# A change to a kernel

A Trainium2 kernel in raw Bass. Each change is traced through the code before it is run; then its result is given, and at the end why.

## The inputs

From the reference program:

~~~python
D_MODEL = 2048
BATCH = 1
SEQ = 256
DEPTH = 1
N_MEM = 256
NORM_EPS = 1e-6
SSD_WIDTH = D_MODEL // 2
SSD_HEAD_DIM = 64
SSD_HEADS = SSD_WIDTH // SSD_HEAD_DIM
SSD_GROUPS = 2
SSD_HEADS_PER_GROUP = SSD_HEADS // SSD_GROUPS
SSD_STATE = 128
SSD_CONV = 4
SSD_CHUNK = 128
SSD_CONV_DIM = SSD_WIDTH + 2 * SSD_GROUPS * SSD_STATE
SSD_IN = SSD_WIDTH + SSD_CONV_DIM + SSD_HEADS
RWKV_WIDTH = D_MODEL - SSD_WIDTH
RWKV_HEAD_DIM = 64
RWKV_HEADS = RWKV_WIDTH // RWKV_HEAD_DIM
RWKV_DECAY_RANK = 96
RWKV_AAA_RANK = 96
RWKV_GATE_RANK = 256
RWKV_IN = 3 * RWKV_WIDTH + RWKV_DECAY_RANK + RWKV_AAA_RANK + RWKV_GATE_RANK
RWKV_LN_EPS = 64e-5
MIX_WIDTH = SSD_WIDTH + RWKV_WIDTH
D_IN = SSD_IN + RWKV_IN
XATTN_HEADS = 4
XATTN_HEAD_DIM = D_MODEL // XATTN_HEADS
D_FF = 4 * D_MODEL
GRID_W = 64
CTX_LEN = 256
D_MIX = D_MODEL
HEAD_DIM = 128
NA_WIDTH = D_MIX // 2
NA_HEADS = NA_WIDTH // HEAD_DIM
NA_KH = 8
NA_KW = 16
FN_WIDTH = D_MIX // 4
FN_GROUPS = 4
HY_ORDER = 2
HY_BANDS = 16
def setup_inputs(seed=0):
    out = dict(first_inputs(seed))
    for name, value in second_inputs(seed + 1).items():
        if name != "x":
            out[name + "_2"] = value
    return out
def setup_inputs(seed=0):
    import zlib
    import numpy as np
    out = dict(_drawn_inputs(seed))
    spreads = {}
    factors = {'norm_mix_g': 2.709,
     'ssd_conv_b': 6.753,
     'ssd_norm_g': 4.999,
     'rwkv_w2': 7.308,
     'rwkv_a0': 4.184,
     'rwkv_k_k': 4.581,
     'rwkv_k_a': 3.123,
     'rwkv_ln_w': 8.0,
     'rwkv_ln_b': 8.0,
     'norm_x_g': 8.0,
     'norm_mem_g': 8.0,
     'norm_ffn_g': 3.398,
     'final_norm_g': 2.852,
     'norm1_g_2': 8.0,
     'norm2_g_2': 21.844,
     'na_rpb_2': 64.0,
     'hy_conv_b_2': 40.078,
     'hy_b1_2': 7.274,
     'hy_b2_2': 8.0,
     'hy_freq_2': 8.0,
     'hy_bias_2': 8.0,
     'mix_norm_g_2': 35.392,
     'ffn_conv_b_2': 24.304,
     'final_norm_g_2': 20.679}
    for name, (base, spread) in spreads.items():
        noise = np.random.default_rng([zlib.crc32(name.encode()), seed]).standard_normal(out[name].shape)
        drawn = base * np.exp(spread * noise) if base else spread * noise
        out[name] = jnp.asarray(drawn.astype(out[name].dtype))
    for name, factor in factors.items():
        out[name] = (out[name] * factor).astype(out[name].dtype)
    return out
~~~

## The kernel

This version passes the check below. Parts that the changes do not touch are left out, as marked.

~~~python
from contextlib import ExitStack
from itertools import accumulate, islice
import concourse.bass as bass
from concourse import mybir
F32 = mybir.dt.float32
F32R = mybir.dt.float32r
ACT = mybir.ActivationFunctionType
ALU = mybir.AluOpType
AX_X = mybir.AxisListType.X
ADD, SUB, MUL, MAX, MIN = ALU.add, ALU.subtract, ALU.mult, ALU.max, ALU.min
P = 128
T = 256
# ... lines 13 to 29 left out
COLS = [("norm_mix_g", 16), ("conv_w", 48), ("conv_b", 12), ("ssd_g", 8), ("ssd_d", 8), ("dt_bias", 1),
# ... lines 31 to 35 left out
MATS = ["ident", "ones", "bones"]
MATS1 = ["cm", "l1", "t1", "t2", "t4", "t8", "t16", "t32", "strict", "incl"]
def offsets(items):
    out, at = {}, 0
# ... lines 40 to 46 left out
    def up(self, *points):
        self.n += self.by
        for point in points:
            self.points[point] = self.n
        return self.sem, self.by
    def at(self, *point):
        return self.sem, self.points.get(point[0] if len(point) == 1 else point, self.by)
# ... lines 54 to 133 left out
def bc(ap, axis, shape):
    return ap.unsqueeze(axis).to_broadcast(shape)
def build(nc, A_, out):
    top = ExitStack()
    with top:
# ... lines 139 to 142 left out
        def landing(name):
            return count(name, 16)
        def scope(side="left"):
            st = ExitStack()
            return st, lambda name, shape, dt=F32: st.enter_context(nc.sbuf_tensor(name, shape, dt, side=side))
        base, new = scope()
        PSUM = top.enter_context(nc.psum_tensor("psum", [P, 8, 512], F32))
        landing_places, place = scope()
        WRAW = [place(f"wraw{i}", [P, CS]) for i in range(NR)]
        landing_places.close()
        WLO = [new(f"wlo{i}", [P, CS], F32R) for i in range(NR)]
        WHI = [new(f"whi{i}", [P, CS], F32R) for i in range(NH)]
        off, npk = offsets(COLS)
        PK = new("pk", [P, npk])
        MT = new("mats", [P, len(MATS) * P])
        MOD = new("mod", [P, 96, 2])
        GS = new("gs", [P, 3, 16])
        SF = new("sf", [P, 31, 2])
        CB = new("comb", [P, 2])
        ident, ones, bones = (MT[:, i * P:(i + 1) * P] for i in range(3))
        s1, new = scope()
        HX = new("h1", [P, 16, 2 * T], F32R)
        HH, HL = HX[:, :, 0:T], HX[:, :, T:2 * T]
        sm, new = scope()
        M1 = new("m1", [P, len(MATS1) * P + 2 * T])
        m1 = {n: M1[:, i * P:(i + 1) * P] for i, n in enumerate(MATS1)}
        rm128 = M1[:, len(MATS1) * P:len(MATS1) * P + T]
        RS2 = rm128
        rm64 = M1[:, len(MATS1) * P + T:len(MATS1) * P + 2 * T]
        YS = new("ys", [P, 8, T])
        RC2 = new("rc2", [P, 4])
        MO0 = new("mo_0", [P, CN])
# ... lines 175 to 181 stand in the diff
        TM1 = new("tm1", [P, 8, T])
        sx.close()
        sp, new = scope()
        HF = new("hf", [P, 2, 2048])
        SPEC0 = new("spec", [P, 2, 2, 2, 512])
        DF0 = new("dft0", [P, 2, 2, T])
        ZT = new("zt", [33, T])
        FW1 = new("hw1", [33, 64])
        FW2 = new("hw2", [64, 64])
        FW3 = new("hw3", [64, 2048])
        WN = new("win", [P, 2, 2, 512])
        HD = new("hd", [64, 3, T])
        sp.close()
        rk, new = scope("right")
# ... lines 196 to 202 stand in the diff
        CBM = new("cbm", [P, 4, P])
        E = new("e", [P, 16, P])
        XD = new("xd", [P, 2, 1024])
        BM = new("bm", [P, 2, P])
        ST = new("st", [P, 2, 512])
        YK = new("yk", [P, 2, 1024])
# ... lines 209 to 214 stand in the diff
        TM2 = new("tm2", [P, 8, T])
        sx.close()
        sx, new = scope("right")
        new("still_used", [P, 16, T])
        MX = new("mem0", [P, 16, T])
        sx.close()
        sx, new = scope()
        LD, RT = (new(n, [P, 4, T]) for n in ("rld", "rrt"))
        BT, KT, VT, AT = (new(n, [P, 2, 512]) for n in ("rbt", "rkt", "rvt", "rat"))
        CC, IC, KK = (new(n, [P, 4, T]) for n in ("rc", "ric", "rkk"))
        LA, MB, MK, XI = (new(n, [P, 2, 512]) for n in ("rla", "rmb", "rmk", "rxt"))
        SR, EP = (new(n, [P, 2, T]) for n in ("rs", "rep"))
        TW = new("rtw", [96, T])
        PCE = new("rpce", [P, 4, 4])
        OK = new("romka", [P, 8])
        X4 = new("rx4", [P, 4, 512])
        STG = new("stage", [P, 2, 512])
        RING = [t.rearrange("p (a t) -> p a t", t=T) for t in (VT[:, 0, :], VT[:, 1, :], AT[:, 0, :])]
        SQR, RN, KM = (t[:, :, :].rearrange("p a n -> p (a n)").rearrange("p (j t) -> p j t", t=T) for t in (LA, MB, MK))
        B2, K2R = SQR, KM
        G2 = CC[:, :, :].rearrange("p a t -> p (a t)").rearrange("p (k n) -> p k n", k=2)
        M1C = M1[:, 0:len(MATS1) * P].rearrange("p (i t) -> p i t", t=P)
        mask = {n: M1C[:, i, 0:64] for i, n in enumerate(["eye"] + MATS1[1:])}
        sx.close()
        sm.close()
        rk.close()
        xt, new = scope("right")
        XT = new("xt", [P, 16, T])
        r0, new = scope("right")
        GX = new("g", [P, 16, 2 * T], F32R)
        GH, GL = GX[:, :, 0:T], GX[:, :, T:2 * T]
        s4, new = scope()
        TM = new("tm4", [P, 8, T])
        ACC = new("acc4", [P, T])
        AC2 = new("acc4b", [P, T])
# ... lines 250 to 252 left out
        s5, new = scope()
# ... lines 254 to 258 left out
        r1, new = scope("right")
        CH = new("chi", [P, 16, T], F32R)
        CL = new("clo", [P, 16, T], F32R)
        s5, new = scope()
# ... lines 263 to 268 left out
        kv, new = scope()
        K2 = new("k2", [P, 8, 512])
        V2 = new("v2", [P, 4, 1024])
        s6, new = scope()
# ... lines 273 to 281 left out
        s7, new = scope()
# ... lines 283 to 288 left out
        s8, new = scope()
# ... lines 290 to 293 left out
        s6.close()
        kv.close()
        AB = K2[:, 0:4, :].rearrange("p a n -> p (a n)").rearrange("p (q g t) -> p q g t", q=2, t=T)
        ZK, Q1 = K2[:, 4:6, :], K2[:, 6:8, :]
        YF = V2[:, 0:2, :].rearrange("p a (c n) -> p a c n", c=2)
        Q3 = V2[:, 2, :].rearrange("p (c n) -> p c n", c=2)
        s4, new = scope()
        TMA = new("tma", [P, 8, T])
        ACA = new("acca", [P, T])
        SQA = new("sqa", [P, 2, T])
        RSA = new("rsa", [P, 2, T])
        FX = new("h2", [P, 11, 2 * T], F32R)
        FH, FL = FX[:, :, 0:T], FX[:, :, T:2 * T]
        GA = new("ga", [P, 11, T])
        GP = new("gp", [P, 4, T + 2])
        CV = new("cv", [P, 2, T])
        UB = new("ub", [P, 4, T])
        KXD = nc.dram_tensor("kx_scratch", (P, 16, T), F32).ap()
        VXD = nc.dram_tensor("vx_scratch", (P, 2, 2048), F32).ap()
        SPD = nc.dram_tensor("spec_scratch", (P, 4096), F32).ap()
        def col(name, j=0, rows=P):
            return PK[0:rows, off[name] + j:off[name] + j + 1]
        def cols_of(name, j, n):
            return PK[:, off[name] + j:off[name] + j + n]
        w_in = [landing(f"chunk{i}") for i in range(NR)]
        hi, lo, mm = count("hi"), count("lo"), count("mm")
        ev_a, ev_v = count("evac_act"), count("evac_dve")
        ada = Stage(count, "ada")
# ... lines 322 to 328 stand in the diff
        d_xt, d_kx, d_cx, d_ms, d_df, d_fc, d_sp, d_out = (landing(n) for n in ("xt", "kx", "cx", "ms", "df", "fc", "sp", "out"))
        d_bi = [landing("bi0"), landing("bi1")]
        fills = count("fills")
        chunks, blocks_made, plain, summed = [], [], set(), {}
        def chunk(w, k0, k, m, c0, n):
            chunks.append((A_[w][(k0 + k) * P:(k0 + k + m) * P, c0:c0 + n].rearrange("(k p) n -> p k n", p=P), m, n))
            return len(chunks) - 1, k, m
        def plan(name, w, k0, kt, spans, by, together=1):
            PL[name] = []
            for group in [spans[:together]] + [[span] for span in spans[together:]]:
                ck = min(CS // group[0][1], 4)
                ids = [[] for _ in group]
                for (c0, n), mine in zip(group, ids):
                    PL[name].append((len(blocks_made), c0, n, mine))
                    blocks_made.append(by)
                for k in range(0, kt, ck):
                    m = min(ck, kt - k)
                    for (c0, n), mine in zip(group, ids):
                        mine.append(chunk(w, k0, k, m, c0, n))
                        yield
        def in_order(blocks):
            return sorted((i, bi, ci, g, n, k0, m, ids) for bi, (g, c0, n, ids) in enumerate(blocks)
                          for ci, (i, k0, m) in enumerate(ids))
        def cols(a, b, step=CN):
            return [(c, min(step, b - c)) for c in range(a, b, step)]
        def plan_ada(name, a, b):
            PL[name] = []
            for n in range(a, b):
# ... lines 357 to 517 left out
        def gemm_tok_p(e, blocks, lhs, need):
            for bi, (g, c0, n, ids) in enumerate(blocks):
                for i, k0, m in ids:
# ... lines 521 to 526 left out
                    for r, (XH, XL, sl) in enumerate(lhs):
                        o = tok_tile(g, r, n)
                        for kk in range(m):
                            k = k0 + kk
                            last = i == ids[-1][0] and kk == m - 1
                            e.matmul(o, XH[:, k, sl], w_hi[:, kk, 0:n], start=k == 0 and r * n % 512 == 0, stop=False,
                                     skip_group_check=True)
                            e.matmul(o, XL[:, k, sl], w_hi[:, kk, 0:n], start=False, stop=False, skip_group_check=True)
                            x = e.matmul(o, XH[:, k, sl], w_lo[:, kk, 0:n], start=False, stop=last, skip_group_check=True)
# ... lines 536 to 556 left out
        def ada_first_a(e):
            for g in range(4):
                e.dma_start(X0[:, 4 * g:4 * g + 4, :], A_["x"][:, 4 * g:4 * g + 4, :]).then_inc(*d_x0[g].up("all"))
            e.dma_start(MT[:, :], A_["mats"]).then_inc(*d_mt.up("all"))
            sf = SF[:, :, :].rearrange("p k m -> p m k")
            e.wait_ge(*d_pk.at("all"))
            e.activation(sf[:, 0, 0:16], cols_of("c", 0, 16), ACT.Silu)
            e.activation(sf[:, 1, 0:16], cols_of("c_ctx", 0, 16), ACT.Silu).then_inc(*ada.a.up("sf"))
        def ada_first_v(e):
            e.wait_ge(*d_mt.at("all"))
            e.reduce_max(CB[:, :], ident.rearrange("p (c r) -> p r c", r=32)[:, 0:2, :], AX_X).then_inc(*ada.v.up("comb"))
# ... lines 568 to 609 left out
        def modulation_v(e, n):
            e.wait_ge(*ada.p.at("mod", n))
            e.tensor_tensor(MOD[:, 4 * n:4 * n + 4, :], PSUM[:, ada_bank(n), 0:8].rearrange("p (n c) -> p n c", c=2),
                            bc(cols_of("ada_b", 4 * n, 4), 2, [P, 4, 2]), ADD).then_inc(*ada.v.up(("mod", n)))
# ... lines 614 to 743 left out
        def normed_v(e, s, src, tmp, rs, H, L, gain, shift):
# ... lines 745 to 748 left out
            for g in range(4):
# ... lines 750 to 752 left out
                if shift:
                    x = e.tensor_tensor(t, src[:, 4 * g:4 * g + 4, :], bc(rs, 1, [P, 4, T]), MUL)
# ... lines 755 to 805 left out
        def x_high(e, g):
            e.wait_ge(*d_x0[g].at("all"))
# ... lines 808 to 815 left out
        def mem_landed(e):
            e.wait_ge(*d_mem.at("all"))
# ... lines 818 to 827 left out
        def load_filters(e):
            e.dma_start(ZT[:, :], A_["zt"]).then_inc(*d_h1.up())
            e.dma_start(FW1[:, :], A_["hy_w1"]).then_inc(*d_h1.up())
            e.dma_start(FW2[:, :], A_["hy_w2"]).then_inc(*d_h1.up("all"))
            e.dma_start(FW3[:, :], A_["hy_w3"]).then_inc(*d_h3.up())
            e.dma_start(WN[:, :, :, :].rearrange("p a b t -> p (a b t)"), A_["win"]).then_inc(*d_h3.up("all"))
            e.dma_start(DF0[:, :, :, :].rearrange("p a b t -> p (a b t)"), A_["dft"][:, 0:1024]).then_inc(*d_df0.up("all"))
        def spectrum_g(e):
# ... lines 836 to 840 left out
            e.dma_start(SPD, SPEC0[:, :, :, :, :].rearrange("p a b c n -> p (a b c n)")).then_inc(*d_spec.up("all"))
        def spectrum_p(e):
            d = [HD[:, i, :] for i in range(3)]
            yield
            for layer, (wt, rhs) in enumerate(((FW1, ZT[:, :]), (FW2, d[2]))):
                if layer == 0:
                    e.wait_ge(*d_h1.at("all"))
# ... lines 848 to 853 left out
            e.wait_ge(*d_h3.at("all"))
# ... lines 855 to 862 left out
            e.wait_ge(*d_df0.at("all"))
# ... lines 864 to 876 left out
        def spectrum_v(e):
            d = [HD[:, i, :] for i in range(3)]
            yield
            for layer, bias in enumerate(("hy_b1", "hy_b2")):
                e.wait_ge(*spt.p.at("layer", layer))
                e.tensor_scalar(d[0], PSUM[0:64, 6 + layer, 0:T], col(bias, rows=64), col("hy_freq", rows=64), ADD,
# ... lines 883 to 905 left out
                yield
                yield
        def spectrum_a(e):
            d = [HD[:, i, :] for i in range(3)]
            yield
            for layer in range(2):
                e.wait_ge(*spt.v.at("turned", layer))
                if layer:
                    e.wait_ge(*spt.p.at("layer", 1))
                e.activation(d[2], d[0], ACT.Sin).then_inc(*spt.a.up(("sin", layer)))
                yield
            for n in range(4):
                yield
            for o in range(2):
                yield
                for ri in range(2):
                    for f in range(2):
                        e.wait_ge(*spt.p.at("spec", o, ri, f))
                        x = e.activation(SPEC0[:, o, ri, f, :], PSUM[:, 4 + 2 * ri + f, :], ACT.Copy)
                    x.then_inc(*spt.a.up(("spec", o, ri)))
                    yield
        def ssd_evac_v(e, g, q, t, what):
            e.wait_ge(*mm.at("tile", g, q))
            if t == 0:
                e.wait_ge(*fn.v.at("rs"))
            ps = tile_of(g, q)
            if t < 8:
                x = e.tensor_tensor(ZZ[:, t, :], ps, RS1[:, :], MUL)
# ... lines 934 to 940 stand in the diff
                e.wait_ge(*ev_v.at("ssd", t))
                e.activation(ZZ[:, t, :], ZZ[:, t, :], ACT.Silu).then_inc(*ssd.a.up(("gate", t)))
        def rwkv_evac_v(e, g, q, t, what):
            e.wait_ge(*mm.at("tile", g, q))
            if t == 0:
                e.wait_ge(*fills.at("zpad"))
            e.tensor_tensor(U(t), tile_of(g, q), RS1[:, :], MUL).then_inc(*ev_v.up((what, g), ("rwkv", t)))
        CONV = [8, 9, 10, 11] + list(range(8))
        def ssd_v(e):
            e.wait_ge(*ev_v.at("ssd", 20))
            e.wait_ge(*fills.at("xpad"))
            for n, j in enumerate(CONV):
                b = AC[:, j % 2, :]
                if n > 1:
                    e.wait_ge(*ssd.a.at("xs", n - 2))
                e.tensor_scalar(b, XB[:, j, 3:T + 3], col("conv_w", 36 + j), None, MUL).then_inc(*ssd.v.up())
                for i in (2, 1, 0):
                    e.wait_ge(*ssd.v.now())
                    e.scalar_tensor_tensor(b, XB[:, j, i:i + T], col("conv_w", 12 * i + j), b, MUL, ADD).then_inc(*ssd.v.up(("conv", n)))
                yield
            d = [DT[0:16, i, :] for i in range(4)]
            e.tensor_scalar(d[0], d[0], col("dt_bias", rows=16), None, ADD).then_inc(*ssd.v.up())
            e.wait_ge(*ssd.v.now())
            e.scalar_tensor_tensor(d[1], d[0], -1.0, d[0], MUL, MAX).then_inc(*ssd.v.up("abs"))
            yield
            yield
            e.wait_ge(*ssd.a.at("ln"))
            e.scalar_tensor_tensor(d[0], d[0], 0.0, d[1], MAX, ADD).then_inc(*ssd.v.up())
            e.wait_ge(*ssd.v.now())
            e.tensor_scalar(d[3], d[0], d[2][:, 0:1], -1.0, MUL, MUL).then_inc(*ssd.v.up())
            e.wait_ge(*ssd.v.now())
            e.wait_ge(*d_m1.at("all"))
# ... lines 973 to 983 stand in the diff
                e.wait_ge(*ssd.p.at("xt", c))
                if c == 0:
                    e.wait_ge(*ssd.v.at("cst"))
                e.tensor_tensor(XD[:, c, :].rearrange("p (h d) -> p h d", d=64),
                                PSUM[:, 4 + 2 * c:6 + 2 * c, :].rearrange("p b (h d) -> p (b h) d", d=64),
                                bc(DTT[:, c, :], 2, [P, 16, 64]), MUL).then_inc(*ssd.v.up(("xd", c)))
                yield
            for c in range(2):
                csb = PSUM[:, 4:8, :].rearrange("p b (h l) -> p (b h) l", l=P)
                e.wait_ge(*ssd.p.at("csb", c))
                if c == 0:
                    e.tensor_tensor(DE[:, 0, :], csb[:, :, 127], CST[:, 0, :], SUB).then_inc(*ssd.v.up("de"))
                else:
                    e.wait_ge(*ssd.p.at("yd", 0))
                for b in range(4, 8):
                    h4 = slice(4 * b - 16, 4 * b - 12)
                    e.tensor_tensor(E[:, h4, :], csb[:, h4, :], bc(CST[:, c, h4], 2, [P, 4, P]), SUB).then_inc(*ssd.v.up(("seg", c, b)))
                    e.wait_ge(*ssd.v.now())
                    e.tensor_scalar(E[:, h4, :], E[:, h4, :], 0.0, None, MIN).then_inc(*ssd.v.up(("neg", c, b)))
                    yield
                for q in range(4):
                    e.wait_ge(*ssd.a.at("exp", c, 4 + q))
                    e.tensor_tensor(E[:, 4 * q:4 * q + 4, :], E[:, 4 * q:4 * q + 4, :], bc(CBM[:, 2 * c + q // 2, :], 1, [P, 4, P]),
                                    MUL).then_inc(*ssd.v.up(("el", c, q)))
                    if q % 2:
                        yield
                if c == 0:
                    e.wait_ge(*ssd.a.at("de"))
                    e.tensor_tensor(XE.rearrange("p (h d) -> p h d", d=64), XD[:, 0, :].rearrange("p (h d) -> p h d", d=64),
                                    bc(DE[:, 0, :], 2, [P, 16, 64]), MUL).then_inc(*ssd.v.up("xe"))
# ... lines 1014 to 1035 stand in the diff
                                MUL).then_inc(*ssd.v.up(("gated", g)))
                yield
            yield
            for g in range(2):
                yield
                e.wait_ge(*ssd.a.at("rg", g))
                e.reciprocal(RGS[:, g, :], RGS[:, g, :]).then_inc(*ssd.v.up())
                e.wait_ge(*ssd.v.now())
                for j in range(4 * g, 4 * g + 4):
# ... lines 1045 to 1050 stand in the diff
                e.activation(XB[:, j, 3:T + 3], AC[:, j % 2, :], ACT.Silu, bias=col("conv_b", j)).then_inc(*ssd.a.up(("xs", n)))
                yield
            d = [DT[0:16, i, :] for i in range(4)]
            e.activation(d[2][:, 0:1], col("a_log", rows=16), ACT.Exp)
            e.wait_ge(*ssd.v.at("abs"))
            e.activation(d[1], d[1], ACT.Exp, scale=-1.0).then_inc(*ssd.a.up())
            yield
            e.wait_ge(*ssd.a.now())
# ... lines 1059 to 1064 stand in the diff
            yield
            yield
# ... lines 1067 to 1074 stand in the diff
                    e.activation(E[:, h4, :], E[:, h4, :], ACT.Exp).then_inc(*ssd.a.up(("exp", c, b)))
                    yield
                yield
                yield
                if c == 0:
                    yield
                    for g in range(2):
                        e.wait_ge(*ssd.p.at("st", g))
                        e.activation(ST[:, g, :], PSUM[:, 4 + g, :], ACT.Copy).then_inc(*ssd.a.up(("st", g)))
                yield
                if c == 0:
                    e.wait_ge(*ssd.p.at("yd", 0))
                    e.activation(YK[:, 0, :], PSUM[:, 6:8, :].rearrange("p b n -> p (b n)"), ACT.Copy).then_inc(*ssd.a.up("yk"))
                yield
            yield
            for g in range(2):
                e.wait_ge(*ssd.v.at("gated", g))
                e.activation(ZZ[:, 4 * g:4 * g + 4, :], YS[:, 4 * g:4 * g + 4, :], ACT.Square).then_inc(*ssd.a.up(("zsq", g)))
                yield
            for g in range(2):
                e.wait_ge(*ssd.p.at("ss", g))
                e.activation(RGS[:, g, :], PSUM[:, 4 + g, 0:T], ACT.Sqrt, bias=col("eps6"), scale=1.0 / 512).then_inc(*ssd.a.up(("rg", g)))
            yield
            yield
            yield
        def psum_of_ssd_read(e):
            e.wait_ge(*ssd.a.end())
            e.wait_ge(*ssd.v.end())
        def ssd_p(e):
            for n in range(12):
                yield
            d = [DT[0:16, i, :] for i in range(4)]
            yield
            yield
# ... lines 1109 to 1122 stand in the diff
                x = e.transpose(PSUM[:, 6, g * 128:g * 128 + 128], XB[:, 8 + g, 3:131], ident)
            x.then_inc(*ssd.p.up("bm"))
# ... lines 1125 to 1149 stand in the diff
                yield
                yield
                if c == 0:
                    yield
                    e.wait_ge(*ssd.v.at("xe"))
                    for g in range(2):
                        e.matmul(PSUM[:, 4 + g, :], BM[:, g, :], XE[:, g * 512:g * 512 + 512], start=True,
# ... lines 1157 to 1181 stand in the diff
            for g in range(2):
                e.wait_ge(*ssd.a.at("zsq", g))
                for i in range(4):
                    x = e.matmul(PSUM[:, 4 + g, 0:T], ones, ZZ[:, 4 * g + i, :], start=i == 0, stop=i == 3)
                x.then_inc(*ssd.p.up(("ss", g)))
            yield
            yield
            yield
        def row(j):
            return (j + 2) % 28
        def UU(a, b):
            return RK[:, row(a):row(a) + b - a, 1:T + 1]
        def U(j):
            return RK[:, row(j), 1:T + 1]
        def two(b):
            return PSUM[:, b:b + 2, :].rearrange("p b (j t) -> p (b j) t", t=T)
        def flat(t):
            return t.rearrange("p a t -> p (a t)")
        LEVELS = (2, 4, 8, 16, 32)
        def m8(n):
            return bc(mask[n], 1, [P, 8, 64])
        def m24(n):
            return bc(bc(mask[n], 1, [P, 4, 64]), 1, [P, 2, 4, 64])
        def by8(t):
            return t.rearrange("p (h t) -> p h t", t=64)
        def by24(t):
            return t.rearrange("p (b j t) -> p b j t", b=2, t=64)
        def both_banks(tq, half):
# ... lines 1210 to 1222 left out
        def load_w2(e, hf):
            c = slice(512 * hf, 512 * hf + 512)
            e.dma_start(BT[0:96, 0, :], A_["rw2"][:, c]).then_inc(*d_w2.up())
            e.dma_start(KT[0:96, 0, :], A_["ra2"][:, c]).then_inc(*d_w2.up(("half", hf)))
        def mixing_g(e):
            e.tensor_tensor(M1C[:, 1:10, 0:64], M1C[:, 1:10, 0:64], M1C[:, 1:10, 64:128], ADD).then_inc(*rw.g.up())
            e.tensor_tensor(M1C[:, 0, 0:64], ident[:, 0:64], ident[:, 64:128], ADD).then_inc(*rw.g.up("masks"))
# ... lines 1230 to 1234 left out
        def half_g(e, hf):
            c0, p0 = 512 * hf, 4 * hf
            rr, kq = UU(p0, p0 + 4), UU(8 + p0, 12 + p0)
            pce = bc(PCE[:, :, :], 3, [P, 4, 4, 64])
# ... lines 1239 to 1266 left out
            e.dma_start(G2, A_["rg2"].rearrange("(k p) n -> p k n", p=P)[:, :, c0:c0 + 512]).then_inc(*d_g2.up(("half", hf)))
# ... lines 1268 to 1273 left out
            if hf:
                e.wait_ge(*rw.p.at("s3", 1))
                e.dma_start(XT[:, :, :], A_["x"]).then_inc(*d_xt.up("all"))
            yield f"half{hf}"
        def pair_g(e, hf, tq):
# ... lines 1279 to 1293 left out
            e.tensor_tensor(EP[:, tq, :].rearrange("p (j c) -> p j c", c=64), bc(mask["eye"], 1, [P, 4, 64]),
                            bc(PCE[:, :, 1 + tq], 2, [P, 4, 64]), MUL).then_inc(*rw.g.up(("ep", *t.key)))
# ... lines 1296 to 1425 left out
        def half_a(e, hf):
# ... lines 1427 to 1452 left out
            e.activation(LD[:, :, :], LD[:, :, :], ACT.Exp).then_inc(*rw.a.up(("eld", hf)))
            yield 0.5
            e.activation(RT[:, :, :], CC[:, :, :], ACT.Exp).then_inc(*rw.a.up(("rt", hf)))
            e.activation(CC[:, :, :], CC[:, :, :], ACT.Exp, scale=-1.0).then_inc(*rw.a.up(("ec", hf)))
# ... lines 1457 to 1521 left out
        def to_heads(e, bank, src, what):
            for half in range(2):
                if half:
                    e.wait_ge(*rw.p.at(what, "left"))
                for j in (half, 2 + half):
                    r = slice(32 * j, 32 * j + 32)
                    for q in range(2):
                        at = 32 * j + 16 * q
                        x = e.matmul(PSUM[64 * q:64 * q + 64, bank + j // 2, T * half:T * half + T], ident[r, at:at + 1].to_broadcast([32, 64]),
# ... lines 1531 to 1617 left out
        def pair_p(e, hf, tq):
# ... lines 1619 to 1622 left out
            def turned(b, src, name, swapped=False):
                for j in range(4):
                    if swapped and j % 2:
                        for c in range(2):
                            ts = slice(128 * tq + 64 * c, 128 * tq + 64 * c + 64)
                            x = e.matmul(PSUM[64 - 64 * c:128 - 64 * c, b, 128 * j:128 * j + 128], src[:, j, ts], ident, start=True,
                                         stop=True)
                    else:
                        x = e.transpose(PSUM[:, b, 128 * j:128 * j + 128], src[:, j, tsl], ident)
# ... lines 1632 to 1642 left out
            def one(b, h, c, left, left_at, right, right_at, at, rows, out):
                r, o = (c ^ rows, c ^ out) if h // 2 % 2 else (c, c)
                return e.matmul(PSUM[64 * o:64 * o + 64, b, at:at + 64], cell(left, r, left_at(h)), cell(right, r, right_at(h)),
                                start=True, stop=True)
            def by_parity(half, left, left_at, right, right_at, rows, out):
                for i in range(4):
                    for b, j in ((0, i // 2 * 2), (1, i // 2 * 2 + 1)):
                        q = i % 2
                        for c in range(2):
                            x = one(b0 + b, 2 * j + q, c, left, left_at, right, right_at, T * half + 128 * q + 64 * (j // 2), rows, out)
# ... lines 1653 to 1747 left out
        def xv_evac_a(e, g, r, bi, n, what):
# ... lines 1749 to 1753 left out
            e.dma_start(VXD[:, r, n * bi:n * bi + n], stage(u)).then_inc(*d_stg[u % 4].up(("vx", u), "all"))
        def mixed_of(g):
            return YS[:, 4 * g:4 * g + 4, :] if g < 2 else UU(4 * g - 8, 4 * g - 4)
# ... lines 1757 to 1798 left out
        def factor_p(e, name, acc, bank=4, key="acc"):
# ... lines 1800 to 1814 left out
        def xhead_p(e, hd):
            for st in range(2):
                u = 2 * hd + st
                e.wait_ge(*ev_v.at("q", 4 * hd + 3))
                if u == 0:
                    e.wait_ge(*d_kx.at("all"))
# ... lines 1821 to 1828 left out
            for st in range(2):
# ... lines 1830 to 1832 left out
                for m in range(2):
                    x = e.transpose(PSUM[:, 4 + st, 128 * m:128 * m + 128], p[:, 128 * m:128 * m + 128], ident)
# ... lines 1835 to 1868 left out
        def xhead_a(e, hd):
            if hd == 0:
                product_done(e, "out")
            for st in range(2):
# ... lines 1873 to 1877 left out
                e.activation(TM[:, u % 4, :], PSUM[:, 4 + st, 0:T], ACT.Exp, bias=s[:, 1:2], scale=XSC,
# ... lines 1879 to 1910 left out
            e.scalar_tensor_tensor(r, r, 0.0, RS[:, 0, :], MAX, MUL).then_inc(*ev_v.up(("up", i, t)))
# ... lines 1912 to 1983 left out
        def v2_evac_a(e, half, g, r, bi, n, what):
            e.wait_ge(*mm.at("tile", g, r))
            e.activation(V2[:, 2 * half + r, n * bi:n * bi + n], tok_tile(g, r, n), ACT.Copy).then_inc(*ev_a.up((what, g), ("v2", half)))
# ... lines 1987 to 1994 left out
        def na_g(e, h):
            if h == 0:
                product_done(e, "v2x")
                e.dma_start(MS[:, :, :].rearrange("p a t -> p (a t)"), A_["namask"]).then_inc(*d_ms.up("all"))
            if h > 1:
                e.wait_ge(*nat.v.at("s", 2 * (h - 2) + 1))
            e.dma_start(BI[:, h % 2, :, :], A_["bias"][h].rearrange("(a p) t -> p a t", p=P)).then_inc(*d_bi[h % 2].up(("head", h)))
            if h == 0:
                e.wait_ge(*d_ms.at("all"))
# ... lines 2004 to 2011 left out
        def na_scores_p(e, u):
            h = u // 2
            if u == 0:
                e.wait_ge(*ev_a.at("v2", 1))
                e.wait_ge(*ev_a.at("k2", 0))
                e.wait_ge(*ev_a.at("v2", 0))
# ... lines 2018 to 2022 left out
        def na_turn_p(e, u):
# ... lines 2024 to 2026 left out
            for k in range(4):
                x = e.transpose(PSUM[:, 5, 128 * k:128 * k + 128], weights_of(u)[:, 128 * k:128 * k + 128], ident)
# ... lines 2029 to 2081 left out
        def na_exp_a(e, u):
            p, s = weights_of(u), SM6[:, u % 8, :]
            e.wait_ge(*nat.v.at("m", u))
            e.activation(p, p, ACT.Exp, bias=s[:, 1:2], accum_out=s[:, 2:3]).then_inc(*nat.a.up(("e", u)))
# ... lines 2086 to 2112 left out
        def fourier_p(e):
            for g in range(4):
                if g == 0:
                    e.wait_ge(*d_fc.at("all"))
# ... lines 2117 to 2254 left out
        def hyena_p(e):
            yield from idle(4)
            for o in range(2):
# ... lines 2258 to 2261 left out
                for tq in range(2):
                    for j in range(4):
                        x = e.transpose(PSUM[:, 4 + tq, 128 * j:128 * j + 128], HY[:, j, 1 + 128 * tq:129 + 128 * tq], ident)
                    x.then_inc(*hyn.p.up(("zt", o, tq)))
                    yield
                for ri in range(2):
                    e.wait_ge(*(hyn.a.at("zk", o, 1)))
                    if o == 0 and ri == 0:
                        e.wait_ge(*d_df.at("all"))
# ... lines 2271 to 2306 left out
        def second_v(e, lo_to):
# ... lines 2308 to 2314 left out
            def four(g):
                if g > 1:
                    e.wait_ge(*(sn.v.at("lo1", 3) if g == 2 else sn.v.at("lo", g - 2)))
                e.tensor_tensor(tmp2(g), XT[:, 4 * g:4 * g + 4, :], bc(RSA[:, 0, :], 1, [P, 4, T]), MUL).then_inc(*sn.v.up(("scaled", g)))
# ... lines 2319 to 2404 left out
        def sync(e):
            e.dma_start(PK[:, :], A_["pack"]).then_inc(*d_pk.up("all"))
# ... lines 2407 to 2417 left out
        def tensor(e):
            side = Side(then(lambda e: e.wait_ge(*d_mt.at("all")), e), sums_p(e, fn, TM1, False, 0.3), idle(1), spectrum_p(e))
# ... lines 2420 to 2507 left out
        def vector(e):
# ... lines 2509 to 2512 left out
            side = Side(then(ada_first_v, e), sums_v(e, fn, RS1[:, :], None, 0.3), then(fn.ended, e), spectrum_v(e))
# ... lines 2514 to 2533 left out
            e.wait_ge(*d_xt.at("all"))
# ... lines 2535 to 2625 left out
        def scalar(e):
# ... lines 2627 to 2631 left out
            side = Side(idle(1), sums_a(e, fn, X0, TM1, RS1[:, :], None, 0.3), then(fn.ended, e), spectrum_a(e))
# ... lines 2633 to 2635 left out
            e.wait_ge(*d_spec.at("all"))
# ... lines 2637 to 2676 left out
            side = Side(idle(6), norm_a(e, ctx, CX, TM, RS[:, 1, :], "eps6", CH, lambda j: GS[:, 0, j:j + 1],
                                        lambda j: MOD[:, j, 1:2], lambda e: e.wait_ge(*d_cx.at("all"))))
# ... lines 2679 to 2730 left out
            made(product)
            for t in range(13, 16):
                squares_a(e, "out2", t, ACA[:, :], SQA, "acc")
            e.wait_ge(*sn.v.at("gain"))
            second_a(e, hi_to)
            for i in range(4):
                for _ in stream(e, hi_to, 3, PL[f"ga{i}"], lambda e, g, q, t, what: gate_evac_a(e, i, g, q, t, what),
                                lambda e, t: gate_post_a(e, i, t)):
                    pass
                for _ in stream(e, hi_to, 3, PL[f"uu{i}"], lambda e, g, q, t, what: uu_evac_a(e, i, g, q, t, what), lambda e, t: uu_post_a(e, i, t),
                                lambda e, ci: ci < 1 and gate_post_a(e, i, 10)):
                    pass
                for _ in stream(e, hi_to, 3, PL[f"dd{i}"], None,
                                (lambda e, t: squares_a(e, "dd3", t, ACA[:, :], SQA, "acc")) if i == 3 else None,
                                lambda e, ci: ci < 1 and uu_post_a(e, i, 10)):
                    pass
            for t in range(14, 16):
                squares_a(e, "dd3", t, ACA[:, :], SQA, "acc")
            factor_a(e, "dd3", RSA[:, 0, :])
        def gpsimd(e):
            ada_first_g(e)
            e.wait_ge(*d_x0[3].at("all"))
            load_filters(e)
            sums_g(e, fn, TM1)
            fn.ended(e)
            spectrum_g(e)
            spt.ended(e)
            e.wait_ge(*d_spec.at("all"))
# ... lines 2759 to 2765 stand in the diff
            load_w2(e, 0)
            sums_g(e, mem, TM2)
            mixing_g(e)
            mem.ended(e)
            side = Side(half_g(e, 0), half_g(e, 1))
            side.rest()
            rw.ended(e)
            mx.ended(e)
            e.wait_ge(*ada.p.at("mod", NA0 - 1))
            for landed_all in d_stg:
                e.wait_ge(*landed_all.at("all"))
            e.dma_start(KX[:, :, :], KXD).then_inc(*d_kx.up())
            e.dma_start(VX[:, :, :], VXD).then_inc(*d_kx.up("all"))
            for t in range(16):
                squares_g(e, "out", t, ACC[:, :], SQ2, "acc")
            for t in range(16):
                squares_g(e, "xo", t, ACC[:, :], SQ2, "acc")
            xat.ended(e)
            e.dma_start(CX[:, :, :], A_["ctx"]).then_inc(*d_cx.up("all"))
            for _ in norm_g(e, ctx, TM):
                pass
            for t in range(16):
                both_squares_g(e, t)
            e.wait_ge(*ada.v.at("mod", 23))
            e.memset(HY[:, :, 0:1], 0.0).then_inc(*fills.up())
            e.memset(HY[:, :, T + 1:T + 2], 0.0).then_inc(*fills.up("hpad"))
            for h in range(8):
                for _ in na_g(e, h):
                    pass
            nat.ended(e)
            e.dma_start(DF[:, :, :, :].rearrange("p a b t -> p (a b t)"), A_["dft"]).then_inc(*d_df.up("all"))
            e.dma_start(FC[:, :], A_["fft"]).then_inc(*d_fc.up("all"))
# ... lines 2798 to 2829 left out
def _layout(inp):
# ... lines 2831 to 2846 left out
    parts = {
        "norm_mix_g": cols(a["norm_mix_g"]), "conv_w": tiles(a["ssd_conv_w"][0, :, 0]), "conv_b": cols(a["ssd_conv_b"]),
        "ssd_g": cols(a["ssd_norm_g"]), "ssd_d": cols(np.repeat(a["ssd_d"][0], 64)), "dt_bias": padded(a["ssd_dt_bias"]),
# ... lines 2850 to 2867 left out
    m1 = [c >= r, level(r, c, 1)] + [level(c, r, s) for s in (1, 2, 4, 8, 16, 32)] + [same & (r < c), same & (r <= c)]
    t = np.arange(256)
    m1 += [np.broadcast_to(t % 128 != 0, (128, 256)), np.broadcast_to(t % 64 != 0, (128, 256))]
    d["mats1"] = np.concatenate(m1, axis=1).astype(f)
    d["comb"] = np.array([[1, 0], [0, 1], [1, 0], [0, 1]], f)
    d["sel"] = np.repeat(np.eye(16), 128, axis=1).astype(f)
# ... lines 2874 to 2885 left out
    cl, sl = np.cos(w * (np.outer(t, t) % 256)), np.sin(w * (np.outer(t, t) % 256))
# ... lines 2887 to 2889 left out
    d["fft"] = np.ascontiguousarray(np.concatenate([km(cl * n), km(-sl * n), cd, sd], axis=1).astype(f))
# ... lines 2891 to 2928 left out
~~~

## The check

Each version is built for the chip and then run in the instruction-level simulator with its race detector on. The run must end, and the outputs must be finite and agree with the reference within bounds. A version can fail by a data race, a semaphore race, a deadlock, NaN or inf, wrong values, a read of memory that it has not written, or a refusal by the build. The simulator fills memory that was never written with NaN and refuses most reads of bytes that still belong to an earlier tile.

## Change 1, to the kernel above

~~~diff
--- before.py
+++ after.py
@@ -175,7 +175,7 @@
         sb, new = scope()
         ZZ = new("zz", [P, 8, T])
         XB = new("xb", [P, 12, T + 3])
-        DT = new("dt", [16, 4, T])
+        DT = new("dt", [P, 4, T])
         RS1 = new("rs1", [P, T])
         sx, new = scope()
         X0 = new("x0", [P, 16, T])
@@ -196,7 +196,6 @@
         RK = new("rk", [P, 28, T + 1])
         sc, new = scope()
         AC = new("cacc", [P, 2, T])
-        SEL = new("sel", [16, 16 * P])
         DTT = new("dtt", [P, 2, 16])
         CST = new("cst", [P, 2, 16])
         DE = new("de", [P, 2, 16])
@@ -209,6 +208,8 @@
         RGS = ST[:, :, 0:T]
         XE = YK[:, 1, :]
         CSR = DT[0:16, 1, :]
+        CSR4 = [DT[32 * r:32 * r + 16, 1, :] for r in range(4)]
+        ED = XD[:, 0, :].rearrange("p (j l) -> p j l", l=P)
         sc.close()
         sb.close()
         sx, new = scope()
@@ -322,7 +323,7 @@
         fn, spt, ssd, mem, rw, mx = (Stage(count, n) for n in ("fnorm", "spec", "ssd", "mem", "rwkv", "mix"))
         res, xat, ctx, ff1, sn = (Stage(count, n) for n in ("res", "xattn", "ctx", "ffn1", "norm2"))
         inn, nat, hyn, fou, mgd, ff2 = (Stage(count, n) for n in ("inner", "na", "hyena", "fourier", "merged", "ffn2"))
-        d_pk, d_mt, d_m1, d_sel = (landing(n) for n in ("pk", "mt", "m1", "sel"))
+        d_pk, d_mt, d_m1 = (landing(n) for n in ("pk", "mt", "m1"))
         d_x0 = [landing(f"x0_{g}") for g in range(4)]
         d_h1, d_h3, d_df0, d_spec, d_mem, d_w2, d_g2 = (landing(n) for n in ("h1", "h3", "df0", "spec", "mem", "w2", "g2"))
         d_stg = [landing(f"stg{i}") for i in range(4)]
@@ -934,7 +935,7 @@
             elif t < 20:
                 x = e.tensor_tensor(XB[:, t - 8, 3:T + 3], ps, RS1[:, :], MUL)
             else:
-                x = e.tensor_tensor(DT[:, 0, :], ps[0:16, :], RS1[0:16, :], MUL)
+                x = e.tensor_tensor(DT[0:16, 0, :], ps[0:16, :], RS1[0:16, :], MUL)
             x.then_inc(*ev_v.up((what, g), ("ssd", t)))
         def gate_a(e, t):
             if t < 8:
@@ -973,11 +974,11 @@
             e.tensor_tensor_scan(CSR, rm128[0:16, :], d[3], 0.0, MUL, ADD).then_inc(*ssd.v.up("csr"))
             yield
             e.wait_ge(*ssd.p.at("dtt"))
-            v2 = PSUM[:, 4, 0:64].rearrange("p (c a h) -> p c a h", c=2, a=2)
+            v2 = PSUM[:, 5, 0:64].rearrange("p (c a h) -> p c a h", c=2, a=2)
             e.tensor_copy(DTT[:, :, :], v2[:, :, 0, :])
             e.tensor_copy(CST[:, :, :], v2[:, :, 1, :]).then_inc(*ssd.v.up("cst"))
             e.wait_ge(*ssd.p.at("cb"))
-            e.tensor_tensor(CBM[:, :, :], PSUM[:, 5, :].rearrange("p (a l) -> p a l", l=P), bc(m1["cm"], 1, [P, 4, P]),
+            e.tensor_tensor(CBM[:, :, :], PSUM[:, 7, :].rearrange("p (a l) -> p a l", l=P), bc(m1["cm"], 1, [P, 4, P]),
                             MUL).then_inc(*ssd.v.up("cbm"))
             yield
             for c in range(2):
@@ -1014,22 +1015,22 @@
                     yield
                 yield
                 if c == 1:
+                    e.wait_ge(*ssd.a.at("ed"))
                     e.wait_ge(*ssd.p.at("yo"))
-                    e.tensor_tensor(YK[:, 1, :].rearrange("p (h d) -> p h d", d=64),
-                                    PSUM[:, 4:6, :].rearrange("p b (h d) -> p (b h) d", d=64), bc(DE[:, 1, :], 2, [P, 16, 64]),
+                    e.tensor_tensor(YK[:, 1, :], PSUM[:, 4:6, :].rearrange("p b n -> p (b n)"), ED.rearrange("p j l -> p (j l)"),
                                     MUL).then_inc(*ssd.v.up("yo"))
                     e.wait_ge(*ssd.v.now())
                     e.wait_ge(*ssd.p.at("yd", 1))
                     e.tensor_tensor(YK[:, 1, :], YK[:, 1, :], PSUM[:, 6:8, :].rearrange("p b n -> p (b n)"),
                                     ADD).then_inc(*ssd.v.up("yk"))
                 yield
+            e.wait_ge(*ssd.v.at("yk"))
+            e.wait_ge(*ssd.a.at("yk"))
             for g in range(2):
-                for b in (4 + 2 * g, 5 + 2 * g):
-                    e.wait_ge(*ssd.p.at("yt", b))
-                    for j in (2 * b - 8, 2 * b - 7):
-                        x = e.scalar_tensor_tensor(YS[:, j, :], XB[:, j, 3:T + 3], col("ssd_d", j),
-                                                   PSUM[:, b, (j % 2) * T:(j % 2) * T + T], MUL, ADD)
-                    x.then_inc(*ssd.v.up(("ys", b)))
+                for j in range(4 * g, 4 * g + 4):
+                    x = e.scalar_tensor_tensor(by_chunk(YS[:, j, :]), by_chunk(XB[:, j, 3:T + 3]), col("ssd_d", j),
+                                               YK[:, :, 128 * j:128 * j + 128], MUL, ADD)
+                x.then_inc(*ssd.v.up(("ys", g)))
                 e.wait_ge(*ssd.v.now())
                 e.wait_ge(*ssd.a.at("gate", 7))
                 e.tensor_tensor(YS[:, 4 * g:4 * g + 4, :], YS[:, 4 * g:4 * g + 4, :], ZZ[:, 4 * g:4 * g + 4, :],
@@ -1045,6 +1046,8 @@
                     x = e.scalar_tensor_tensor(YS[:, j, :], YS[:, j, :], col("ssd_g", j), RGS[:, g, :], MUL, MUL)
                 x.then_inc(*ssd.v.up(("done", g)))
             yield
+        def by_chunk(t):
+            return t.rearrange("p (c l) -> p c l", c=2)
         def ssd_a(e):
             for n, j in enumerate(CONV):
                 e.wait_ge(*ssd.v.at("conv", n))
@@ -1059,6 +1062,10 @@
             e.activation(d[1], d[1], ACT.Ln, bias=col("one", rows=16)).then_inc(*ssd.a.up("ln"))
             yield
             yield
+            e.wait_ge(*ssd.v.at("csr"))
+            for r in range(1, 4):
+                x = e.activation(CSR4[r], CSR, ACT.Copy)
+            x.then_inc(*ssd.a.up("rows"))
             e.wait_ge(*ssd.p.at("bm"))
             e.activation(BM[:, :, :], PSUM[:, 6, 0:256].rearrange("p (g n) -> p g n", g=2), ACT.Copy).then_inc(*ssd.a.up("bm"))
             yield
@@ -1067,8 +1074,13 @@
             for c in range(2):
                 if c == 0:
                     e.wait_ge(*ssd.v.at("de"))
-                    e.activation(DE[:, 0, :], DE[:, 0, :], ACT.Exp)
-                    e.activation(DE[:, 1, :], CST[:, 1, :], ACT.Exp).then_inc(*ssd.a.up("de"))
+                    e.activation(DE[:, 0, :], DE[:, 0, :], ACT.Exp).then_inc(*ssd.a.up("de"))
+                else:
+                    e.wait_ge(*ssd.p.at("csb", 1))
+                    for q in range(2):
+                        cs_q = PSUM[64 * q:64 * q + 64, 4:8, :].rearrange("p b (i r l) -> p (b i) r l", r=2, l=P)[:, :, q, :]
+                        x = e.activation(ED[64 * q:64 * q + 64, :, :], cs_q, ACT.Exp)
+                    x.then_inc(*ssd.a.up("ed"))
                 for b in range(4, 8):
                     h4 = slice(4 * b - 16, 4 * b - 12)
                     e.wait_ge(*ssd.v.at("neg", c, b))
@@ -1109,14 +1121,14 @@
             yield
             e.wait_ge(*ssd.v.at("csr"))
             for c in range(2):
-                e.transpose(PSUM[:, 4, 32 * c:32 * c + 16], d[0][:, 128 * c:128 * c + 128], ident[0:16, 0:16])
-                x = e.transpose(PSUM[:, 4, 32 * c + 16:32 * c + 32], CSR[:, 128 * c:128 * c + 128], ident[0:16, 0:16])
+                e.transpose(PSUM[:, 5, 32 * c:32 * c + 16], d[0][:, 128 * c:128 * c + 128], ident[0:16, 0:16])
+                x = e.transpose(PSUM[:, 5, 32 * c + 16:32 * c + 32], CSR[:, 128 * c:128 * c + 128], ident[0:16, 0:16])
             x.then_inc(*ssd.p.up("dtt"))
             e.wait_ge(*ssd.a.at("xs", 3))
             for c in range(2):
                 for g in range(2):
                     sl = slice(3 + 128 * c, 131 + 128 * c)
-                    x = e.matmul(PSUM[:, 5, (2 * c + g) * 128:(2 * c + g) * 128 + 128], XB[:, 8 + g, sl], XB[:, 10 + g, sl],
+                    x = e.matmul(PSUM[:, 7, (2 * c + g) * 128:(2 * c + g) * 128 + 128], XB[:, 8 + g, sl], XB[:, 10 + g, sl],
                                  start=True, stop=True)
             x.then_inc(*ssd.p.up("cb"))
             for g in range(2):
@@ -1125,25 +1137,27 @@
             yield
             e.wait_ge(*ssd.a.at("xs", 11))
             for c in range(2):
-                if c == 0:
+                if c:
                     e.wait_ge(*ssd.v.at("cbm"))
-                else:
                     e.wait_ge(*ssd.a.at("bm"))
                 for j in range(8):
+                    if c == 0 and j == 4:
+                        e.wait_ge(*ssd.v.at("cst"))
                     x = e.transpose(PSUM[:, 4 + 2 * c + j // 4, (j % 4) * 128:(j % 4) * 128 + 128],
                                     XB[:, j, 3 + 128 * c:131 + 128 * c], ident)
                 x.then_inc(*ssd.p.up(("xt", c)))
                 yield
-            e.wait_ge(*d_sel.at("all"))
+            e.wait_ge(*ssd.a.at("rows"))
             for c in range(2):
                 if c == 0:
                     e.wait_ge(*ssd.v.at("xd", 1))
                 else:
                     e.wait_ge(*ssd.a.at("yk"))
-                for h in range(16):
-                    b = 4 + h // 4
-                    x = e.matmul(PSUM[:, b, (h % 4) * 128:(h % 4) * 128 + 128], SEL[:, h * P:(h + 1) * P],
-                                 CSR[:, 128 * c:128 * c + 128], start=True, stop=True)
+                for i in range(4):
+                    for r in range(4):
+                        at = 32 * r + 4 * r + i
+                        x = e.matmul(PSUM[:, 4 + r, 128 * i:128 * i + 128], ident[32 * r:32 * r + 16, at:at + 1].to_broadcast([16, P]),
+                                     CSR4[r][:, 128 * c:128 * c + 128], start=True, stop=True)
                 x.then_inc(*ssd.p.up(("csb", c)))
                 for b in range(4, 8):
                     yield
@@ -1157,25 +1171,20 @@
                                  stop=True).then_inc(*ssd.p.up(("st", g)))
                 yield
                 e.wait_ge(*ssd.v.at("el", c, 3))
+                if c == 1:
+                    e.wait_ge(*ssd.a.at("ed"))
                 for h in range(16):
-                    b = 6 + h // 8
-                    x = e.matmul(PSUM[:, b, (h % 8) * 64:(h % 8) * 64 + 64], E[:, h, :], XD[:, c, h * 64:h * 64 + 64],
-                                 start=True, stop=True)
+                    q, j = h % 2, h // 2
+                    x = e.matmul(PSUM[64 * q:64 * q + 64, 6 + j // 4, 128 * (j % 4):128 * (j % 4) + 128], XD[:, c, 64 * h:64 * h + 64],
+                                 E[:, h, :], start=True, stop=True)
                 x.then_inc(*ssd.p.up(("yd", c)))
                 if c == 1:
                     e.wait_ge(*ssd.a.at("st", 1))
-                    for g in range(2):
-                        x = e.matmul(PSUM[:, 4 + g, :], XB[:, 10 + g, 131:259], ST[:, g, :], start=True, stop=True)
+                    for j in range(8):
+                        x = e.matmul(PSUM[:, 4 + j // 4, 128 * (j % 4):128 * (j % 4) + 128], ST[:, j // 4, 128 * (j % 4):128 * (j % 4) + 128],
+                                     XB[:, 10 + j // 4, 131:259], start=True, stop=True)
                     x.then_inc(*ssd.p.up("yo"))
                 yield
-            e.wait_ge(*ssd.v.at("yk"))
-            e.wait_ge(*ssd.a.at("yk"))
-            for b in range(4, 8):
-                for j in (2 * b - 8, 2 * b - 7):
-                    for c in range(2):
-                        x = e.transpose(PSUM[:, b, (j % 2) * T + 128 * c:(j % 2) * T + 128 * c + 128],
-                                        YK[:, c, 128 * j:128 * j + 128], ident)
-                x.then_inc(*ssd.p.up(("yt", b)))
             yield
             yield
             yield
@@ -2759,7 +2768,6 @@
             e.memset(XB[:, :, 0:3], 0.0).then_inc(*fills.up("xpad"))
             e.memset(RK[:, :, 0:1], 0.0).then_inc(*fills.up("zpad"))
             e.dma_start(M1[:, :], A_["mats1"]).then_inc(*d_m1.up("all"))
-            e.dma_start(SEL[:, :], A_["sel"]).then_inc(*d_sel.up("all"))
             e.wait_ge(*ssd.p.at("yd", 1))
             e.dma_start(MX[:, :, :], A_["mem"]).then_inc(*d_mem.up("all"))
             ssd.ended(e)
~~~

### Trace

1. The hunks, in order.
   - `DT` grows from 16 to 128 partitions, with the same bytes per partition.
   - `SEL` (16 x 2048 fp32, 8192 B) leaves scope `sc`.
   - `CSR4` is four row views of `DT` at partitions 0, 32, 64 and 96. `ED` is a view of `XD[:, 0, :]`.
   - Landing `d_sel` goes.
   - The evacuation of tile 20 is sliced to 16 rows.
   - In `ssd_v`, `dtt` is read from bank 5 and `cb` from bank 7.
   - The final product takes `ED`, and `YS` reads `YK` directly.
   - `ssd_a` adds `rows` and `ed` and drops the `DE[:, 1]` exp.
   - In `ssd_p`, `dtt` and `cb` move banks, the `xt` waits change, `csb` uses `ident` columns, and `yd`/`yo` are transposed. The `yt` transposes go.
   - gpsimd loses the `sel` DMA.

2. Does `CSR4` feed the right head? For r=0, i=0, `at`=0. For r=2, i=1, `at`=73, which is row 9 of the slice starting at 64, so head 9. For r=3, i=3, `at`=111, row 15, so head 15. The output is bank 4+r, column 128*i, so head h lies at 4+h//4 as before. The four row tiles write four different banks, which is what the Trainium skill's PSUM page asks of row tiles.

3. Who writes rows 32 to 111 of `DT[:, 1]`? Three ACT copies from `CSR`, after `ssd.v.at("csr")`, with `rows` on the last. ACT is strict FIFO and PE waits on `ssd.a.at("rows")` before `csb`. ACT needs `csr` from DVE, and DVE reaches `csr` after `ln`, which ACT issued earlier. No cycle arises here.

4. Bank moves. `dtt` writes bank 5 and `xt` c=0, j=4 to 7 overwrites it; `if c == 0 and j == 4` waits for `cst`, after both DVE copies. j=0 to 3 write bank 4, which `dtt` no longer uses. `cb` fills bank 7 and `bm` bank 6; `xt` c=1 writes 6 and 7 after `cbm` and `bm`. The earlier tenants of bank 7 in the spectrum are ACT evacuations that pair it with bank 6 (the `spec` loop, ri=1), ahead of `xs` 3 if the ACT side order is as printed. The driver of the ssd stage is left out.

5. `yd` and `yo` layout. h=0 gives q=0, j=0: partitions 0-63, bank 6, column 0. h=5 gives q=1, j=2: partitions 64-127, column 256. h=15 gives q=1, j=7: bank 7, column 384. `XD[:, c, 64h:+64]` is [128, 64] and `E[:, h, :]` is [128, 128], so the output is [64, 128], head channel by time. `YK[:, c, 128j:+128]` is then channel tile j for chunk c, which `by_chunk` matches. The removed transposes are not needed, and their waits on both `yk` events reappear in DVE.

6. `ED` values. The rearrangement `(i r l)` with r=2 splits each bank into heads 4b'+2i+r, so `(b i)` is j and r is q. Rows 64q get exp of head 2j+q, as `YK` is laid out. Before it overwrites `XD[:, 0]`, readers are `yd` 0 and the `xe` product. `csb` 1 follows both on PE (PE waits `xe` before `st`, and `yk` before `csb` 1). Those uses are ordered.

7. Who else touches banks 4 to 7 while `ed` reads them? ACT waits only `ssd.p.at("csb", 1)` and then reads `PSUM[64 * q:64 * q + 64, 4:8, :]`. DVE for c=1 waits `csb` 1 and `yd` 0, the latter already past, then reads `csb[:, h4, :]` from banks 4, 5, 6, 7 for `seg`. Is there a wait between them? DVE's next waits are its own `now()`; it waits for ACT only at `exp`. ACT's `neg` wait comes after the two `ed` instructions. So both engines start from the same increment and read the same banks and quadrants. The Trainium skill's PSUM page counts ScalarE-read with VectorE-read on one bank x quadrant as a `PSUM_COLLISION`. In the old code ACT exponentiated `CST` in SBUF, so this is new. `yd` and `yo` do wait `ed`, so PE's overwrites are closed; the read pair is not.

8. Removing `SEL` moves what lies after it. `sc` is a left scope. After it closes, the right scope holds `still_used` (16384 B) and then `MX` (16384 B) below `RK`. gpsimd fills `MX` after only `ssd.p.at("yd", 1)`. Is `MX` clear of data used after `yd` 1?

9. Let S be the start of `sc` and R the bottom of `RK`; `MX` is R-32768 to R-16384. Old offsets: `SEL` 2048-10240, `CBM` to 12672, `E` to 20864, `XD` to 29056, `BM` to 30080, `ST` to 34176, `YK` to 42368. `yo` reads `ST` after `yd` 1, so the old layout needed R-S <= 46464 (or `MX` wholly above 42368, R-S >= 75136). The later left scope starts 25760 B below S and totals 70752 B, so R-S >= 44992. The ring sizes are left out, so S itself cannot be formed; the reserved name `still_used` fits the narrow case, 44992 to 46464.

10. In that case the new offsets are `E` 4480-12672, `XD` to 20864, `BM` to 21888, `ST` to 25984, `YK` to 34176. `MX` starts between 12224 and 13696 and ends between 28608 and 30080. It covers most of `ED` (12672-16768), all of `ST`, and the start of `YK`. After `yd` 1, PE still reads `ST` for `yo`, DVE reads `ED`, and the `YS` loop reads `YK`. The DMA waits for none of these, a second unordered overlap. In the wide case this one vanishes; step 7 does not depend on it.

11. Remaining places. `YK[:, 1]` is written after `st` has read `XE`. `RGS` overlays `ST` only after `zsq` and `ss`, behind `yo`. No operand breaks an engine rule: ACT reads PSUM and writes fp32 SBUF, and matmuls are fp32 to PSUM.

12. Weighing: arithmetic, shapes and waits for the new layout agree, and no deadlock shows. Two accesses lack an order: the ACT and DVE reads of banks 4-7 after `csb` 1, met first and independent of hidden sizes, and the memory DMA onto `ST`, `ED` and `YK` now 8192 B lower, resting on the inferred layout. Either is a conflict that the race detector should report, ahead of any value comparison. The forecast is a data race.

Verdict before the run: it fails with a data race (chance of passing: 8 in 100).

### Result

The version failed with a data race.

~~~text
PsumBankConflict: PSUM bank conflict (core 0): DVE READ(psum) and the earlier Activation READ(psum) both use PSUM bank 4, partitions 0-31, and nothing orders them: the earlier instruction is Activation instruction #143 and engine DVE is only synchronized with Activation instructions through #141.
Prior Instruction I-29657 : ACT Activation wait:S[s_ssd_pe]>=10 out=[dt.float32@xd_set:[[2048, 64], [1, 1024]]] in=[dt.float32@psum_set+2048:[[4096, 64], [256, 8], [1, 128]], 0, 1, 0] func=ActivationFunctionType.Exp 
Current Instruction I-23940 : DVE TensorTensor wait:S[s_ssd_pe]>=9 out=[dt.float32@e_set:[[2048, 128], [1, 512]]] in=[dt.float32@psum_set+2048:[[4096, 128], [1, 512]], dt.float32@cst_set+16:[[32, 128], [1, 4], [0, 128]]] op=AluOpType.subtract  update:S[s_ssd_dve]++1
~~~

## Trying a fix

Step 7 found it: Activation #143, waiting `s_ssd_pe` >= 10, is the first `ed` exp; the DVE subtract is `seg` for c=1, b=4. DVE must wait `ed` first. Step 10's `MX` load also needs ordering; only `ssd.ended` also covers `RGS`, which overlays `ST`.

~~~diff
--- before.py
+++ after.py
@@ -997,4 +997,5 @@
                 else:
                     e.wait_ge(*ssd.p.at("yd", 0))
+                    e.wait_ge(*ssd.a.at("ed"))
                 for b in range(4, 8):
                     h4 = slice(4 * b - 16, 4 * b - 12)
@@ -2769,7 +2770,6 @@
             e.memset(RK[:, :, 0:1], 0.0).then_inc(*fills.up("zpad"))
             e.dma_start(M1[:, :], A_["mats1"]).then_inc(*d_m1.up("all"))
-            e.wait_ge(*ssd.p.at("yd", 1))
+            ssd.ended(e)
             e.dma_start(MX[:, :, :], A_["mem"]).then_inc(*d_mem.up("all"))
-            ssd.ended(e)
             load_w2(e, 0)
             sums_g(e, mem, TM2)
~~~

ACT issues `ed` after only `csb` 1, which needs nothing from DVE's c=1 part, so the new wait orders the four `seg` reads without a cycle. The `MX` load then starts after the last use of `ED`, `ST`, `YK` and `RGS`. The risk is a left-out engine order that needs `d_mem` before the ssd stage ends; that would deadlock. It looks unlikely, since `TM2` already overlays ssd's tiles. Hidden layout overlaps or wrong values remain possible. Chance of passing: 85 in 100.

The patched version passed the check.

The run confirms that the patched version passes the check; it was not run on a chip. The `ed` wait cures the reported conflict and gives up the overlap of the `ED` exps with DVE's c=1 `seg` reads. "DVE must wait `ed` first" is too strict: ACT could instead wait for DVE's last c=1 `seg` read, which needs nothing from `ed`. The `MX` hunk was not tested alone, and its need rests on left-out sizes; it gives up the early load. "only `ssd.ended`" is too strong: `ssd.v.up(("done", g))` at g=1 follows the last `RGS` read. The forecast's engine order is a guess at left-out lines.

## Why change 1 failed

The deciding rule comes from the message and from the Trainium skill's PSUM page: two engines on one bank and quadrant collide, reads against reads included. Before the change ACT exponentiated `CST` in SBUF there, so DVE alone read the banks at that point.

A chip would be harmed when the reads overlap: that page measured ScalarE-read with VectorE-read raising `PSUM_COLLISION`, with mostly wrong data read. This kernel on a chip: not run.

The trace in hindsight. The forecast was right. Step 7 decided it.

Two statements are too wide. Step 4 says bank 7's spectrum tenants "are ACT evacuations"; DVE also reads it at layer 1, through `PSUM[0:64, 6 + layer, 0:T]`. Step 7 says DVE "waits for ACT only at `exp`"; it later also waits `ed` and `yk`, though after the `seg` reads.

Steps 9 and 10 rest on an unprinted base for the narrow case. No run reported that overlap. The patched version starts the `MX` load after `ssd.ended(e)`, so its pass does not show whether the overlap was real. Step 4 also leaned on a left-out driver.

To carry over. When a change gives a second engine a read of PSUM banks that another engine also reads, look for an order between the two readers, by a wait of either on the other or through a third engine. Reads of one bank and quadrant by ScalarE and VectorE collide when they overlap in time, and a wait of both on the same producer does not keep them apart.
